# A change to a kernel

A Trainium2 kernel in raw Bass. Each change is traced through the code before it is run; then its result is given, and at the end why.

## The inputs

From the reference program:

~~~python
D_MODEL = 1024
BATCH = 1
SEQ = 1024
DEPTH = 1
DEC_BATCH = 8
DEC_SEQ = 4
PAST_LEN = 256
PAGE_SIZE = 128
MIX_WIDTH = D_MODEL
M_HEADS = 4
M_HEAD_DIM = MIX_WIDTH // 2 // M_HEADS
M_WIDTH = M_HEADS * M_HEAD_DIM
M_CHUNK = 64
A_HEADS = 8
A_HEAD_DIM = (MIX_WIDTH - M_WIDTH) // A_HEADS
A_WIDTH = A_HEADS * A_HEAD_DIM
IDX_HEADS = 8
IDX_DIM = 64
TOPK_MAX = 256
Q_BLOCK = 128
ROPE_THETA = 500000.0
ROT_FRACTION = 4
D_FF = -(-8 * D_MODEL // (3 * 256)) * 256
ALPHA = (2 * DEPTH) ** 0.25
BETA = (8 * DEPTH) ** -0.25
LN_EPS = 1e-5
IN_SPLITS = (M_WIDTH, M_WIDTH, M_WIDTH, M_WIDTH, M_HEADS, M_HEADS,
             A_WIDTH, A_WIDTH, A_WIDTH,
             IDX_HEADS * IDX_DIM, IDX_DIM, IDX_HEADS)
IN_DIM = sum(IN_SPLITS)
kernel_name = "hymba_mlstm_dsa_deepnorm_step"
_drawn_inputs = setup_inputs
def setup_inputs(seed: int = 0) -> dict:
    key = jax.random.key(seed)
    ks = jax.random.split(key, 24)
    n_pages = PAST_LEN // PAGE_SIZE
    n_used = DEC_BATCH * n_pages
    n_pool = n_used + n_used // 4
    nrm = lambda k, shape, scale: jax.random.normal(k, shape, jnp.float32) * scale
    f_bias = jnp.linspace(3.0, 6.0, M_HEADS, dtype=jnp.float32)
    b_gate = jnp.concatenate([nrm(ks[10], (DEPTH, M_HEADS), 0.1),
                              f_bias[None, :] + nrm(ks[11], (DEPTH, M_HEADS), 0.1)], axis=-1)
    return {
        "x_prompt": nrm(ks[0], (BATCH, SEQ, D_MODEL), 1.0),
        "x_sample": nrm(ks[1], (DEC_BATCH, DEC_SEQ, D_MODEL), 1.0),
        "cache_k": nrm(ks[2], (DEPTH, n_pool, PAGE_SIZE, A_HEADS, A_HEAD_DIM), 1.0),
        "cache_v": nrm(ks[3], (DEPTH, n_pool, PAGE_SIZE, A_HEADS, A_HEAD_DIM), 1.0),
        "cache_kidx": nrm(ks[4], (DEPTH, n_pool, PAGE_SIZE, IDX_DIM), 1.0),
        "state_C": nrm(ks[5], (DEPTH, DEC_BATCH, M_HEADS, M_HEAD_DIM, M_HEAD_DIM), 0.1),
        "state_n": nrm(ks[6], (DEPTH, DEC_BATCH, M_HEADS, M_HEAD_DIM), 0.1),
        "state_m": nrm(ks[7], (DEPTH, DEC_BATCH, M_HEADS), 1.0),
        "page_table": jax.random.permutation(ks[8], n_pool)[:n_used].reshape(DEC_BATCH, n_pages).astype(jnp.int32),
        "w_in": nrm(ks[9], (DEPTH, D_MODEL, IN_DIM), D_MODEL ** -0.5),
        "b_gate": b_gate,
        "w_out": nrm(ks[12], (DEPTH, MIX_WIDTH, D_MODEL), MIX_WIDTH ** -0.5 * BETA),
        "ln1_g": 1.0 + nrm(ks[13], (DEPTH, D_MODEL), 0.05),
        "ln1_b": nrm(ks[14], (DEPTH, D_MODEL), 0.02),
        "w_gate": nrm(ks[15], (DEPTH, D_MODEL, D_FF), D_MODEL ** -0.5),
        "w_up": nrm(ks[16], (DEPTH, D_MODEL, D_FF), D_MODEL ** -0.5),
        "w_down": nrm(ks[17], (DEPTH, D_FF, D_MODEL), D_FF ** -0.5 * BETA),
        "ln2_g": 1.0 + nrm(ks[18], (DEPTH, D_MODEL), 0.05),
        "ln2_b": nrm(ks[19], (DEPTH, D_MODEL), 0.02),
    }
def setup_inputs(seed=0):
    import zlib
    import numpy as np
    out = dict(_drawn_inputs(seed))
    spreads = {}
    factors = {'ln1_b': 2.748, 'ln2_b': 2.846}
    for name, (base, spread) in spreads.items():
        noise = np.random.default_rng([zlib.crc32(name.encode()), seed]).standard_normal(out[name].shape)
        drawn = base * np.exp(spread * noise) if base else spread * noise
        out[name] = __import__('jax').numpy.asarray(drawn.astype(out[name].dtype))
    for name, factor in factors.items():
        out[name] = (out[name] * factor).astype(out[name].dtype)
    return out
~~~

## The kernel

This version passes the check below. Parts that the changes do not touch are left out, as marked.

~~~python
import concourse.bass as bass
from concourse import mybir
from contextlib import ExitStack
F32 = mybir.dt.float32
F32R = mybir.dt.float32r
BF16 = mybir.dt.bfloat16
U8 = mybir.dt.uint8
I32 = mybir.dt.int32
ALU = mybir.AluOpType
ACT = mybir.ActivationFunctionType
P = 128
D = 1024
KD = D // P
SEQ = 1024
NB, NT = 8, 4
SMP = NB * NT
T = SEQ + SMP
TILES = SEQ // P + 1
LAST = TILES - 1
CH = T // 3
MH = 4
AH, AD = 8, 64
AW = AH * AD
PAGES = 2
PAST = PAGES * P
SC_W = PAST + SMP
# ... lines 27 to 29 left out
ALPHA = 2 ** 0.25
# ... lines 31 to 39 left out
FIRST_SPARSE = TOPK // P
def rows(i):
    return SMP if i == LAST else P
def build(nc, x_prompt, x_sample, cache_k, cache_v, cache_kidx, state_C, state_n, state_m, page_table,
# ... lines 44 to 49 left out
    with ctx:
        def sem(name):
            return ctx.enter_context(nc.semaphore(name))
# ... lines 53 to 55 left out
        def put(name, word, n, dt=F32):
            return nc.alloc_sbuf_tensor_at(name, [P, n], dt, offset=arena_base + 4 * word)[:, :]
# ... lines 58 to 81 left out
        scd = take(SC_W, "sample_scores")
# ... lines 83 to 96 left out
        moT = iqT
# ... lines 98 to 103 left out
        score, at = {}, 0
# ... lines 105 to 135 left out
        chosen_flat, chosen, at = put("chosen", kiT_at, sum(widths[FIRST_SPARSE:]), U8), {}, 0
# ... lines 137 to 141 left out
        v_tm = take(TILES * AW, "v").rearrange("p (i n) -> p i n", n=AW)
# ... lines 143 to 167 left out
        late = []
        def tm_jobs(g, u, turned):
            out = []
            for i in range(TILES):
                out.append(("tm", g, u, i))
                if late:
                    out.append(late.pop(0))
                elif turned and i >= 2:
                    out.append(("tr", g, u, i - 2))
            done = sum(j[:3] == ("tr", g, u) for j in out)
            late.extend([("tr", g, u, i) for i in range(done, TILES)] if turned else [])
            return out
        jobs, first_unit = [], tm_jobs("iq", 0, True)
        for i in range(TILES):
            jobs += [("xT", i, 0), ("xT", i, 1)]
            if i >= 2:
                jobs += first_unit[:2]
                first_unit = first_unit[2:]
        jobs += first_unit + tm_jobs("iq", 1, True)
        for c in range(3):
            jobs += [("ikf", c)] + ([late.pop(0)] if late else [])
        between = [("tm", "av", u, i) for u in range(2) for i in range(TILES)]
        for job in tm_jobs("ik", 0, True):
            jobs.append(job)
            if job[0] == "tm":
                jobs.append(between.pop(0))
        for i in range(FIRST_SPARSE, TILES - 1):
            for h in range(0, AH, 2):
# ... lines 196 to 205 stand in the diff
            jobs += [("fm", g, m, c) for m in range(4) for c in range(3)]
        pos = {job: n for n, job in enumerate(jobs)}
        fm_no = {job: n for n, job in enumerate(j for j in jobs if j[0] == "fm")}
        unit_end = {}
        for n, j in enumerate(jobs):
            if j[0] == "tm" and j[1] != "ik":
                unit_end[unit_no[j[1], j[2]]] = n
            elif j[0] == "fm":
                unit_end[unit_no[j[1], j[2] // 2]] = n
        staged = [j for j in jobs if j[0] == "tm"]
        stage_no = {j: s for s, j in enumerate(staged)}
        rope_jobs = [j for j in staged if j[1] in ("iq", "ik", "ak", "aq")]
        rope_no = {j: r for r, j in enumerate(rope_jobs)}
        store_jobs = [j for j in staged if j[1] in ("ik", "ak", "av", "mv")]
# ... lines 220 to 223 left out
        idx_jobs = [j for j in jobs if j[0] == "idx"]
        idx_no = {j: r for r, j in enumerate(idx_jobs)}
        turned_into = dict(iq=iqT, ik=kiT, ak=kT, aq=qT)
        def tile_cols(i):
            return slice(i * P, i * P + rows(i))
# ... lines 229 to 231 left out
        spread_inv = take(AW, "row_sums_spread")
        kraw_at = top[0]
        kraw = take(2 * PAGES * AW, "key_pages").rearrange("p (s j n) -> p s j n", s=2, j=PAGES)
# ... lines 235 to 240 left out
        sample_end = top[0]
        vpage = [flat[:, 0:4 * PAGES * AW].rearrange("p (b j n) -> p b j n", b=4, j=PAGES)
# ... lines 243 to 247 left out
        PAIRS = AH // 2
        steps2 = [(i, p) for i in reversed(range(LAST)) for p in range(PAIRS)]
        order = {i: LAST - 1 - i for i in range(LAST)}
        N2 = len(steps2)
        WIDE = sum(widths[i] > 512 for i, p in steps2)
        chunks = [-(-widths[i] // 512) for i, p in steps2]
        turns = [[(e, c) for e in range(2) for c in range(chunks[n])] for n in range(N2)]
        units_before = [0] * (N2 + 1)
        turns_before = [0] * (N2 + 1)
        for n, (i, p) in enumerate(steps2):
            units_before[n + 1] = units_before[n] + 2 * chunks[n]
            turns_before[n + 1] = turns_before[n] + len(turns[n]) + (p == PAIRS - 1)
        def ahead(n):
            return n + 1 if n + 1 < WIDE else min(n + 2, N2 - 1)
        def slot_owner(n):
            return n - 2 if n < WIDE else max(n - 4, WIDE - 2 + (n - WIDE) // 2)
# ... lines 264 to 273 stand in the diff
            return dense01[:, 0:P] if i == 0 else dense01[:, P:3 * P]
        v_loaded = sem("v_loaded")
        dense_ready = sem("dense_ready")
# ... lines 277 to 279 left out
        def pe_attention(pe):
            pe.wait_ge(freed, len(jobs))
            def scores(n):
                i, p = steps2[n]
                for c in range(chunks[n]):
# ... lines 285 to 288 left out
                    for e in range(2):
                        pe.matmul(PS[(u + e) % 4][:, 0:wd], qT[64 * e:64 * e + 64, p, tile_cols(i)],
                                  kT[64 * e:64 * e + 64, p, 512 * c:512 * c + wd], start=True, stop=True)\
                            .then_inc(att_scores, 1)
            def turn(n):
                i, p = steps2[n]
                for k, (e, c) in enumerate(turns[n]):
# ... lines 296 to 317 left out
            def values(n):
                i, p = steps2[n]
                if n == 0:
                    pe.wait_ge(v_loaded, 16 * TILES)
                done = turns_before[n] + len(turns[n])
                pe.wait_ge(att_left, act_turns(done))
                pe.wait_ge(att_right, done - act_turns(done))
                if p == 0 and order[i]:
                    pe.wait_ge(att_scaled, order[i])
                for j in range(i + 1):
                    for e in range(2):
                        h = 2 * p + e
                        mm = pe.matmul(PS[7][64 * e:64 * e + 64, p * P:(p + 1) * P], v_tm[:, j, h * AD:(h + 1) * AD],
                                       probT[:, n % 2, e, j, :], start=(j == 0), stop=(j == i),
                                       skip_group_check=True, tile_position=(0, 64 * e))
                mm.then_inc(att_values, 1)
            scores(0)
            sent = 0
            for n in range(N2 + 1):
# ... lines 337 to 345 stand in the diff
                dve.wait_ge(stored[s], 16 * seen[s])
            dve.memset(dense01[:, P:2 * P], 0.0).then_inc(dense_ready, 1)
            dve.tensor_scalar(dense01[:, 0:P], causal, -1.0, None, ALU.mult).then_inc(dense_ready, 1)
            dve.tensor_scalar(dense01[:, 2 * P:3 * P], causal, -1.0, None, ALU.mult).then_inc(dense_ready, 1)
# ... lines 350 to 352 left out
            def mask(n):
                i, p = steps2[n]
                if n >= 2:
                    dve.wait_ge(att_turned, turns_before[slot_owner(n)] + len(turns[slot_owner(n)]))
                if n >= 4:
                    dve.wait_ge(att_exp, 2 * (n - 3))
                for c in range(chunks[n]):
                    wd = min(512, widths[i] - 512 * c)
                    for e in range(2):
# ... lines 362 to 365 left out
                        dve.tensor_tensor_reduce(weights_slot(n, e)[:, 512 * c:512 * c + wd], PS[u % 4][:, 0:wd],
                                                 mask_of(i)[:, 512 * c:512 * c + wd], 1.0,
                                                 lows[:, n % 4, e, 0:1] if c else 3e38, ALU.add, ALU.min,
                                                 lows[:, n % 4, e, c:c + 1]).then_inc(att_masked, 1)
            def take_turned(n):
                i, p = steps2[n]
                for k, (e, c) in enumerate(turns[n]):
# ... lines 373 to 417 left out
        def act_attention(act):
# ... lines 419 to 429 left out
            def take_turned(n):
# ... lines 431 to 441 left out
                if p == PAIRS - 1:
# ... lines 443 to 457 left out
        def sp_attention(sp):
            sp.wait_ge(filled, len(jobs))
            sp.wait_ge(masks_done, n_sparse)
            for i in range(TILES):
                r = rows(i)
                src = v_prompt[0, 0, i * P:(i + 1) * P].rearrange("t h n -> t (h n)") if i < LAST else \
# ... lines 464 to 490 stand in the diff
        def sp_samples(sp):
            for b in (3, 2, 1, 0):
                i = min(i for i in score if sum(widths[FIRST_SPARSE:i + 1]) > b * PAGES * AW)
                sp.wait_ge(att_masked, units_before[PAIRS * (order[i] + 1)])
# ... lines 495 to 511 stand in the diff
                            pe.wait_ge((smp_kact, smp_kdve)[(n - T_RING) % 2], (n - T_RING) // 2 + 1)
                        for q in range(4):
                            mm = pe.transpose(PS[n % T_RING][:, q * P:(q + 1) * P], key_pages(b, j)[:, q * P:(q + 1) * P], ident)
                        mm.then_inc(smp_kT, 1)
# ... lines 516 to 527 left out
            def turn(g):
# ... lines 529 to 531 left out
                for j in range(PAGES):
                    pe.transpose(PS[3][:, j * P:(j + 1) * P], prob_s[:, g, j * P:(j + 1) * P], ident)
                pe.transpose(PS[3][0:SMP, PAGES * P:3 * P], prob_s[:, g, PAST:SC_W], ident).then_inc(smp_turned, 1)
            def values(g):
                o = PS[6 + g]
                pe.wait_ge(smp_put, g + 1)
                pe.wait_ge(vpage_in[g], 16 * PAGES * GB)
                for j in range(PAGES):
                    for b4 in range(GB):
                        cols = slice(32 * b4, 32 * b4 + 32)
                        pe.matmul(o[cols, :], probT_s[:, g, j, cols], vpage[g][:, b4, j, :], start=(j == 0), stop=False,
                                  skip_group_check=True, tile_position=(0, 32 * b4))
                pe.matmul(o, probT_s[0:SMP, g, 2, :], v_tm[0:SMP, LAST, :], start=False, stop=True, skip_group_check=True)\
                    .then_inc(smp_values, 1)
# ... lines 546 to 574 left out
        def act_samples(act):
            def pages(g):
                for n in range(GB * PAGES * g, GB * PAGES * (g + 1), 2):
                    act.wait_ge(smp_kT, n + 1)
# ... lines 579 to 605 left out
        def dve_samples(dve):
            def pages(g):
                for n in range(GB * PAGES * g + 1, GB * PAGES * (g + 1), 2):
                    dve.wait_ge(smp_kT, n + 1)
# ... lines 610 to 612 left out
            def bias(g):
# ... lines 614 to 616 left out
                dve.tensor_scalar(soft[:, g, 1:2], soft[:, g, 0:1], -(AD ** -0.5), None, ALU.mult).then_inc(smp_mask, 1)
            def norm(g):
# ... lines 619 to 621 left out
                dve.tensor_scalar(prob_s[:, g, :], prob_s[:, g, :], soft[:, g, 3:4], None, ALU.mult).then_inc(smp_norm, 1)
            def take(g):
                dve.wait_ge(smp_oT, g + 1)
                for e in range(2):
                    lo, at = 64 * e, 3 * 512 + NT * e
# ... lines 627 to 643 left out
        VE = P + 1
        top[0] = sample_end
        mvx = take(TILES * MH * VE, "mv_and_one").rearrange("p (i h n) -> p i h n", i=TILES, h=MH)
# ... lines 647 to 696 left out
        def sp_rows(sp):
            sp.wait_ge(row_step, 3 + NB)
            sp.dma_start(m_prompt[0, 0, :].rearrange("(h n) -> h n", n=1), m_row[:, SEQ - 1:SEQ]).then_inc(m_stored, 16)
            sp.dma_start(m_sample[0].rearrange("b h -> h b"),
# ... lines 701 to 709 stand in the diff
        def sp_mlstm(sp):
# ... lines 711 to 716 stand in the diff
            sp.wait_ge(c_stored, 16 * MH)
            sp.wait_ge(m_stored, 32)
            sp.wait_ge(n_copied, 1)
# ... lines 720 to 727 left out
        def dve_rows(dve):
# ... lines 729 to 735 left out
            dve.scalar_tensor_tensor(out=b_row, in0=lf, scalar=-1.0, in1=lf, op0=ALU.mult, op1=ALU.max)\
# ... lines 737 to 741 left out
            dve.tensor_tensor_scan(b_row, not_first, lf, 0.0, ALU.mult, ALU.add)
            dve.tensor_tensor_scan(m_row[:, 0:SEQ], lf[:, 0:SEQ], ig[:, 0:SEQ], 0.0, ALU.add, ALU.max)\
                .then_inc(row_step, 1)
            dve.wait_ge(m_in, 16)
            for b in range(NB):
                c = slice(SEQ + NT * b, SEQ + NT * b + NT)
                dve.tensor_tensor_scan(m_row[:, c], lf[:, c], ig[:, c], m_prev[0:MH, LAST + b:LAST + b + 1],
                                       ALU.add, ALU.max).then_inc(row_step, 1)
# ... lines 750 to 794 left out
        def pe_mlstm(pe):
# ... lines 796 to 853 left out
            def outputs(n, e):
# ... lines 855 to 863 left out
                for i in range(2):
                    h = 2 * e + i
                    o = PS[4 + e][0:r, i * VE:(i + 1) * VE]
                    mm = pe.matmul(o, st[0:r, n % 2, h, 0:r], mvx[0:r, c, h, :], start=True, stop=(c == 0),
# ... lines 868 to 872 left out
                    elif c:
                        mm = pe.matmul(o, qg[:, h, tile_cols(c)], state[:, h, (c - 1) % 2, :], start=False, stop=True,
                                       skip_group_check=True)
                mm.then_inc(o_ps, 1)
            def back(n):
# ... lines 878 to 880 left out
                if n:
                    pe.wait_ge(gated, n)
                for h in range(MH):
# ... lines 884 to 890 stand in the diff
            for part in range(2):
                if part == 0:
                    pe.wait_ge(a_put, 1)
# ... lines 894 to 981 left out
        def pool_mlstm(pool):
            pool.wait_ge(filled, len(jobs))
            pool.wait_ge(att_values, N2)
            pool.wait_ge(smp_values, 2)
            pool.memset(mvx[:, :, :, P], 1.0).then_inc(ones_set, 1)
# ... lines 987 to 989 left out
            pool.wait_ge(mv_loaded, 16 * TILES)
            pool.wait_ge(wt_done, 1)
            pool.wait_ge(ones_set, 4)
            for h in range(MH):
# ... lines 994 to 996 left out
                pool.tensor_tensor(vblk[0:SMP, h % 2], mvx[0:SMP, LAST, h, :].unsqueeze(1).to_broadcast([SMP, NB, VE]),
                                   w.unsqueeze(2).to_broadcast([SMP, NB, VE]), ALU.mult).then_inc(vblk_done, 1)
        def dve_mlstm(dve):
            def take_arguments(n, h, j):
                dve.wait_ge(spread_ps, n + 1)
                w = wt[:, h, 512 * j:512 * j + 512].rearrange("p (c t) -> p c t", t=P)
                dve.tensor_tensor(w, spread_bank(n).rearrange("p (c t) -> p c t", t=P),
                                  causal_t.unsqueeze(1).to_broadcast([P, 4, P]), ALU.add).then_inc(spread_taken, 1)
            def take_decays(n, h, j):
                dve.wait_ge(spread_ps, n + 1)
                dve.tensor_copy(gl[:, h, 4 * j:4 * j + 4], spread_bank(n).rearrange("p (c t) -> p c t", t=P)[:, :, P - 1])
                dve.tensor_tensor(qg[:, h, 512 * j:512 * j + 512], spread_bank(n), mq[:, h, 512 * j:512 * j + 512], ALU.mult)\
                    .then_inc(spread_taken, 1)
# ... lines 1010 to 1016 stand in the diff
                for h in range(MH):
                    q = qblk[:, h, :].rearrange("p (b n) -> p b n", n=SMP + NT)[:, :, 0:NT]
                    dve.tensor_tensor(q, g[:, h, :].rearrange("p (b t) -> p b t", t=NT),
                                      mq[:, h, SEQ:T].rearrange("p (b t) -> p b t", t=NT), ALU.mult)
                dve.tensor_copy(gls, g).then_inc(spread_taken, 1)
            def weigh(n):
# ... lines 1023 to 1028 left out
                dve.tensor_tensor(st[0:r, n % 2, :, 0:r], PS[0][0:r, :].rearrange("p (h n) -> p h n", h=MH)[:, :, 0:r],
                                  wt[0:r, :, tile_cols(c)], ALU.mult).then_inc(st_done, 1)
# ... lines 1031 to 1055 left out
            def denominator(n):
# ... lines 1057 to 1064 left out
                dve.scalar_tensor_tensor(out=first, in0=d, scalar=-1.0, in1=em, op0=ALU.mult, op1=ALU.max)\
# ... lines 1066 to 1070 left out
            def gate(n):
# ... lines 1072 to 1074 left out
                dve.tensor_tensor(mq[:, :, tile_cols(c)], PS[6].rearrange("p (h n) -> p h n", h=MH)[:, :, 0:r],
                                  moT[:, :, tile_cols(c)], ALU.mult).then_inc(gated, 1)
            take_samples()
            for h in range(MH):
                take_arguments(spread_no(0, h, 0), h, 0)
            for h in range(MH):
                take_decays(spread_no(1, h, 0), h, 0)
# ... lines 1082 to 1087 stand in the diff
                if n < MH:
                    take_arguments(spread_no(0, n, 1), n, 1)
                    carry_samples(n, 0)
# ... lines 1091 to 1123 left out
        y_acc = put("y_acc", 768, KD * T).rearrange("p (k t) -> p k t", t=T)
# ... lines 1125 to 1155 left out
        x1_hi, x1_lo, x1_scaled = sem("x1_hi"), sem("x1_lo"), sem("x1_scaled")
        y_stored = sem("y_stored")
        MD = D // P
# ... lines 1159 to 1186 left out
        def pe_product(pe, h, i, between=None):
# ... lines 1188 to 1244 left out
        def dve_out(dve):
            nm = norms["first"]
            def add(h, i):
                r, m = rows(i), h * TILES + i
                x = x_tm[i][0:r, 512 * h:512 * h + 512]
                dve.wait_ge(x_back[i >= 4], 16 * 4 if i < 4 else 16 * (TILES - 4))
                dve.wait_ge(y_ps, m + 1)
                dve.scalar_tensor_tensor(out=x, in0=x, scalar=float(ALPHA), in1=product_bank(m)[0:r, :], op0=ALU.mult,
                                         op1=ALU.add).then_inc(added, 1)
                dve.wait_ge(added, m + 1)
                dve.bn_stats(stats[0:r, i, 6 * h:6 * h + 6], x).then_inc(col_stat, 1)
            def spread_of(i):
# ... lines 1257 to 1260 left out
                dve.tensor_scalar(rstd[0:r, i:i + 1], moments[0:r, i, 1:2], float(EPS), None, ALU.add).then_inc(nm["var_in"], 1)
            def centre(i):
# ... lines 1263 to 1266 left out
                dve.tensor_scalar(x, x, moments[0:r, i, 0:1], rstd[0:r, i:i + 1], ALU.subtract, ALU.mult)\
                    .then_inc(nm["centred"], 1)
            def high_of(i):
                for g in range(2):
                    dve.wait_ge(nm["nput"], 2 * i + g + 1)
                    dve.tensor_copy(xs[:, 0, 4 * g:4 * g + 4, tile_cols(i)], y_acc[:, 4 * g:4 * g + 4, tile_cols(i)])\
# ... lines 1273 to 1275 left out
            for i in range(TILES):
                add(0, i)
                if i < 2:
                    mix_low(dve, LOW_BY_DVE[i + 2], mix_lo_dve)
            for i in range(TILES):
                add(1, i)
                spread_of(i)
                if i >= 2:
                    high_of(i - 2)
                centre(i)
# ... lines 1286 to 1296 stand in the diff
            r = rows(i)
            pe.wait_ge(nm["centred"], i + 1)
            if n >= 2:
# ... lines 1300 to 1304 left out
        def act_x1(act):
# ... lines 1306 to 1309 left out
            def put_turned(i):
                for n in (2 * i, 2 * i + 1):
                    act.wait_ge(nm["nT"], n + 1)
                    for k in range(4):
                        m = 4 * (n % 2) + k
                        a = act.activation(y_acc[:, m, tile_cols(i)], PS[6 + n % 2][:, k * P:k * P + rows(i)], ACT.Identity,
# ... lines 1316 to 1343 left out
        def pe_down(pe, g, s, n, d, c):
            pe.wait_ge(d_added, g * (3 * MD) + (n + 1))
# ... lines 1346 to 1351 left out
        def dve_add(dve, g, n, d, c):
            y = y_acc[:, d, c * CH:(c + 1) * CH]
            dve.wait_ge(d_ps, g * (3 * MD) + (3 * MD + n + 1))
            dve.tensor_tensor(y, y, PS[6 + n % 2][:, 0:CH], ALU.add).then_inc(d_added, 1)
        def pe_ffn(pe):
            def gate(g, u, first=False):
                pe.wait_ge(g_lo, g * 2 + (u + 2))
                for c in range(3):
                    ahead = []
                    if first:
                        pe.wait_ge(x1_lo, 2 * NEEDS[c])
# ... lines 1363 to 1395 left out
        def act_ffn(act):
# ... lines 1397 to 1402 left out
            def high_down(g):
                act.wait_ge(wd_in, g * 16 + 16)
                act.wait_ge(d_ps, g * (3 * MD) + 3 * MD)
# ... lines 1406 to 1411 left out
                high_down(g)
                gates_(g, 1)
            with act.Fori(0, GROUPS - 1) as g:
# ... lines 1415 to 1446 stand in the diff
            body(GROUPS - 2, 1)
            body(GROUPS - 1, 0)
        def pool_ffn(pool):
# ... lines 1450 to 1469 left out
        def pe_y(pe):
# ... lines 1471 to 1473 left out
            def turn(c):
                pe.wait_ge(d_added, 3 * MD * LAST_GROUP + (2 + MD * (c + 1)))
# ... lines 1476 to 1506 left out
        def dve_y(dve):
# ... lines 1508 to 1510 left out
            def stat(c):
# ... lines 1512 to 1527 left out
                dve.tensor_scalar(rstd[:, t], moments[:, t, 1], float(EPS), None, ALU.add).then_inc(nm["var_in"], 1)
# ... lines 1529 to 1532 left out
                for i in BATCHES[c]:
                    dve.scalar_tensor_tensor(out=moments[:, i, 0:1], in0=moments[:, i, 0:1], scalar=-1.0,
                                             in1=rstd[:, i:i + 1], op0=ALU.mult, op1=ALU.mult).then_inc(nm["shift"], 1)
            def scale(c):
                dve.wait_ge(nm["gb_in"], 32)
                for i in BATCHES[c]:
                    y = y_tm[i][0:rows(i), :]
                    dve.wait_ge(nm["centred"], i + 1)
                    dve.tensor_tensor(y, y, gain[0:rows(i), :], ALU.mult).then_inc(nm["gained"], 1)
                    if i in BY_DVE:
                        dve.wait_ge(nm["gained"], i + 1)
                        dve.tensor_tensor(y, y, bias_[0:rows(i), :], ALU.add).then_inc(dve_normed, 1)
# ... lines 1545 to 1553 left out
        def pool_y(pool):
            nm = norms["second"]
            for i in range(BY_DVE.start):
                pool.wait_ge(nm["gained"], i + 1)
                y = y_tm[i][0:rows(i), :]
                pool.tensor_tensor(y, y, bias_[0:rows(i), :], ALU.add).then_inc(nm["normed"], 1)
        def sp_phase5(sp):
# ... lines 1561 to 1563 left out
            sp.wait_ge(d_ps, 3 * MD * GROUPS)
# ... lines 1565 to 1588 left out
        def dve_phase5(dve):
            dve.sem_inc(h_made, 3)
            dve.sem_inc(d_added, 2)
            dve_out(dve)
            dve_ffn(dve)
# ... lines 1594 to 1601 stand in the diff
            sp_phase5(sp)
        def pe_rest(pe):
            pe_attention(pe)
# ... lines 1605 to 1607 left out
            pe.sem_inc(d_ps, 3 * MD)
# ... lines 1609 to 1627 left out
        def _(sp):
            sp.dma_start(sq, c_square).then_inc(square_in, 16)
            def load_x(i):
                if i >= 3:
                    sp.wait_ge(filled, pos["xT", i - 3, 1] + 1)
# ... lines 1633 to 1635 left out
            def load_w(n):
                g, u = units[n]
                if n:
                    sp.wait_ge(w_lo, n)
                if n == 4:
                    sp.wait_ge(filled, pos[idx_jobs[-1]] + 1)
                sp.dma_start(wraw[n >= 4], win[:, :, col[g] + HALF * u:col[g] + HALF * (u + 1)]).then_inc(w_in_s, 16)
# ... lines 1643 to 1666 left out
            def store(g, u, i):
                j = ("tm", g, u, i)
                s = stage_no[j] % STG
                if g in ("ak", "ik"):
                    sp.wait_ge(roped, rope_no[j] + 1)
                else:
                    sp.wait_ge(freed, pos[j] + 1)
                smp, prm = dict(ak=(k_sample, k_prompt), av=(v_sample, v_prompt), ik=(kidx_sample, kidx_prompt),
                                mv=(None, None))[g]
                if g == "mv":
                    dst = mv_dram[i * P:i * P + rows(i), :]
# ... lines 1678 to 1690 left out
                    store(g, u, i)
            load_w(3)
            sp.wait_ge(freed, pos["ikf", 2] + 1)
            for w in range(2):
                sp.dma_start(gates[0:MH, w, :], gates[IDX_D + MH * w:IDX_D + MH * w + MH, 0, :]).then_inc(gates_in, 16)
            for job in staged:
                if job[1] in ("ik", "av"):
                    store(*job[1:])
                if job == ("tm", "ik", 0, LAST):
                    sp.dma_start(iw_dram, iw[0:SMP, LAST, :]).then_inc(wcol_in, 16)
                    sp.wait_ge(wcol_in, 16)
                    for b in range(NB):
# ... lines 1703 to 1705 left out
            for n in range(2, len(units)):
                g, u = units[n]
                if 6 <= n + 2 < len(units):
                    load_w(n + 2)
                if g in ("ak", "mv"):
                    store_all(g, u)
                if n == 3:
                    load_w(4)
                    load_w(5)
                if g in ("mk", "mq", "mo"):
                    for m in range(2 * u, 2 * u + 2):
                        for c in range(3):
                            f = fm_no["fm", g, m, c]
                            sp.wait_ge(freed, pos["fm", g, m, c] + 1)
                            sp.dma_start(fm_dram[("mk", "mq", "mo").index(g), m, :, c * CH:(c + 1) * CH],
# ... lines 1721 to 1727 left out
        def _(pe):
            pe.wait_ge(square_in, 16)
            for n, job in enumerate(jobs):
                kind = job[0]
                bank = PS[n % RING]
                if n >= RING:
                    pe.wait_ge(freed, n - RING + 1)
                    if jobs[n - RING][0] == "xT":
                        _, i, j = jobs[n - RING]
# ... lines 1737 to 1745 left out
                elif kind == "tm":
                    _, g, u, i = job
                    if g == "ik":
                        pe.wait_ge(freed, pos["ikf", 2] + 1)
# ... lines 1750 to 1767 left out
                elif kind == "tr":
                    _, g, u, i = job
                    r = rows(i)
                    pe.wait_ge(roped, rope_no["tm", g, u, i] + 1)
# ... lines 1772 to 1774 left out
                elif kind == "idx":
                    _, i, h, c = job
                    wd = min(512, widths[i] - 512 * c)
                    if h == 0 and c == 0:
                        pe.wait_ge(freed, pos["tr", "ik", 0, i] + 1)
# ... lines 1780 to 1782 left out
                elif kind == "kxT":
                    _, q = job
                    if q == 0:
                        pe.wait_ge(kix_in, 2 * 16 * NB * PAGES)
                    for j in range(4):
                        mm = pe.transpose(bank[:, j * P:(j + 1) * P], kix[:, 4 * q + j, :], ident)
                elif kind == "idxd":
                    _, g = job
                    pe.wait_ge(freed, pos["kxT", 3] + 1)
# ... lines 1792 to 1800 left out
                elif kind == "scd":
                    pe.wait_ge(freed, pos["idxd", 1] + 1)
# ... lines 1803 to 1818 left out
        def _(act):
            def high(n):
                act.wait_ge(w_in_s, 16 * (n + 1))
                if n >= 2:
                    act.wait_ge(filled, unit_end[n - 2] + 1)
# ... lines 1824 to 1830 stand in the diff
                    high(unit)
                    if unit == 1:
                        act.wait_ge(wsm_in, 48)
# ... lines 1834 to 1840 left out
                if kind == "tm":
                    _, g, u, i = job
                    s = stage_no[job]
                    if s >= STG:
                        last = staged[s - STG]
                        if last[1] in ("iq", "ik", "ak", "aq"):
                            act.wait_ge(filled, pos[("tr",) + last[1:]] + 1)
# ... lines 1848 to 1852 left out
                if kind == "xT":
                    _, i, j = job
                    out = act.activation(xs1[:, 0, 4 * j:4 * j + 4, tile_cols(i)],
# ... lines 1856 to 1875 left out
                elif kind == "tr":
# ... lines 1877 to 1880 left out
                    else:
                        if g == "ak":
                            act.wait_ge(w_lo, 4)
                        if g == "aq" and i == 0:
                            act.wait_ge(filled, pos["idxd", 1] + 1)
# ... lines 1886 to 1920 left out
        def _(pool):
# ... lines 1922 to 1924 left out
            def rope_tile(job):
# ... lines 1926 to 1932 left out
                pool.wait_ge(freed, pos[job] + 1)
# ... lines 1934 to 1937 left out
                pool.tensor_tensor(t[:, :, 24:32], s[:, :, 0:8], sin[:, :, 8:16], ALU.mult).then_inc(rope_step, 1)
                pool.wait_ge(rope_step, steps + 1)
                pool.tensor_tensor(s[:, :, 0:16], t[:, :, 0:16], t[:, :, 16:32], ALU.add).then_inc(roped, 1)
# ... lines 1941 to 1949 left out
                rope_tile(("tm", "iq", 0, i))
# ... lines 1951 to 1969 left out
        def _(dve):
# ... lines 1971 to 1979 left out
            for job in idx_jobs:
# ... lines 1981 to 1984 left out
                dve.wait_ge(freed, pos[job] + 1)
                src = relu[:, r % 4, 0:wd]
                w = iw[:, i, h:h + 1]
                if h == 0:
                    dve.tensor_scalar(score[i][:, cols], src, w, None, ALU.mult).then_inc(scored, 1)
                else:
                    dve.wait_ge(scored, idx_no["idx", i, h - 1, c] + 1)
                    dve.scalar_tensor_tensor(out=score[i][:, cols], in0=src, scalar=w, in1=score[i][:, cols],
                                             op0=ALU.mult, op1=ALU.add).then_inc(scored, 1)
                if h == AH - 1 and 512 * c + wd == widths[i]:
                    dve.wait_ge(scored, r + 1)
                    diag = score[i][:, widths[i] - P:widths[i]]
                    dve.tensor_tensor(diag, diag, causal, ALU.add).then_inc(causal_done, 1)
            dve.wait_ge(causal_done, n_sparse)
            dve.wait_ge(freed, pos["scd",] + 1)
            sd, m8d = scd[0:SMP, :], m8[0:SMP, 24:32]
            dve.tensor_tensor(sd[:, PAST:SC_W], sd[:, PAST:SC_W], new_mask, ALU.add).then_inc(topk_step, 1)
# ... lines 2002 to 2041 left out
            dve.tensor_scalar(count, count, -1.0, float(TOPK), ALU.mult, ALU.add).then_inc(topk_step, 1)
            step += 1
            dve.wait_ge(topk_step, step)
            for n, i in enumerate(sparse):
# ... lines 2046 to 2048 left out
                dve.tensor_tensor_scan(run, same, same, 0.0, ALU.add, ALU.bypass).then_inc(topk_step, 1)
# ... lines 2050 to 2057 left out
                dve.tensor_scalar(x, x, -NEG, None, ALU.mult).then_inc(masks_done, 1)
# ... lines 2059 to 2067 left out
            dve.tensor_scalar(sd, sd, -2e38, NEG, ALU.is_gt, ALU.mult).then_inc(masks_done, 1)
# ... lines 2069 to 2075 left out
def shape_constants():
# ... lines 2077 to 2088 left out
    pos = np.zeros((TILES, P), f)
    pos[:LAST] = np.arange(SEQ).reshape(LAST, P)
    pos[LAST] = PAST + r % NT
# ... lines 2092 to 2125 left out
~~~

## The check

Each version is built for the chip and then run in the instruction-level simulator with its race detector on. The run must end, and the outputs must be finite and agree with the reference within bounds. A version can fail by a data race, a semaphore race, a deadlock, NaN or inf, wrong values, a read of memory that it has not written, or a refusal by the build. The simulator fills memory that was never written with NaN and refuses most reads of bytes that still belong to an earlier tile.

## Change 1, to the kernel above

~~~diff
--- before.py
+++ after.py
@@ -196,10 +196,11 @@
                 for c in range(-(-widths[i] // 512)):
                     jobs += [("idx", i, h + e, c) for e in range(2)]
                 jobs += [late.pop(0)] if late else []
-                if between and (h == 2 or i >= 5 and h == 6):
+                if len(between) > 3 and h == 4:
                     jobs.append(between.pop(0))
-        assert not between and not late
-        jobs += [("kxT", q) for q in range(4)] + [("idxd", g) for g in range(2)] + [("scd",)]
+        assert len(between) == 3 and not late
+        jobs += [("kxT", q) for q in range(4)] + between[0:1] + [("idxd", 0)] + between[1:2] + [("idxd", 1)]
+        jobs += between[2:3] + [("scd",)]
         for g in ("ak", "aq", "mv"):
             jobs += tm_jobs(g, 0, g in ("ak", "aq")) + tm_jobs(g, 1, g in ("ak", "aq"))
         for g in ("mk", "mq", "mo"):
@@ -264,10 +265,13 @@
         def weights_slot(n, e):
             at = 2048 * (n % 2) + 1024 * e if n < WIDE else 1024 * (n % 4) + 512 * e
             return masked[:, at:at + (1024 if n < WIDE else 512)]
+        by_act = []
+        for n, (i, p) in enumerate(steps2):
+            by_act += [k >= len(turns[n]) // 2 for k in range(len(turns[n]))] + [True] * (p == PAIRS - 1)
         def turned_by_act(t):
-            return t % 2 == 0
+            return by_act[t]
         def act_turns(t):
-            return (t + 1) // 2
+            return sum(by_act[:t])
         def mask_of(i):
             if i >= FIRST_SPARSE:
                 return score[i]
@@ -337,9 +341,11 @@
                 while n < N2 and sent < ahead(n):
                     sent += 1
                     scores(sent)
+                if n and n < WIDE:
+                    values(n - 1)
                 if n < N2:
                     turn(n)
-                if n:
+                if n >= WIDE:
                     values(n - 1)
         def dve_attention(dve):
             for s in range(STG):
@@ -464,27 +470,27 @@
                     v_sample[0].rearrange("b t h n -> (b t) (h n)")
                 sp.dma_start(v_tm[0:r, i, :], src).then_inc(v_loaded, 16)
             sp_mlstm_loads(sp)
-        kpage_in = [sem(f"kpage_in{s}") for s in range(4)]
+        kpage_in = [sem(f"kpage_in{s}") for s in range(3)]
         vpage_in = [sem(f"vpage_in{g}") for g in range(2)]
-        mv_loaded, fm_loaded = sem("mv_loaded"), sem("fm_loaded")
+        mv_loaded, fm_loaded, mo_loaded = sem("mv_loaded"), sem("fm_loaded"), sem("mo_loaded")
         smp_kT, smp_kact, smp_kdve = sem("smp_kT"), sem("smp_kact"), sem("smp_kdve")
         smp_mask, smp_scores, smp_exp, smp_norm = sem("smp_mask"), sem("smp_scores"), sem("smp_exp"), sem("smp_norm")
         smp_turned, smp_put, smp_values, smp_out = sem("smp_turned"), sem("smp_put"), sem("smp_values"), sem("smp_out")
         smp_oT, smp_step, smp_done = sem("smp_oT"), sem("smp_step"), sem("smp_done")
         GB = NB // 2
         T_RING = 3
-        def key_slot(b):
-            return b % 2 if b < 2 or b >= 6 else b // 2 + 1
+        EARLY = 6
+        more_keys = put("more_key_pages", sample_end, 4 * PAGES * AW).rearrange("p (b j n) -> p b j n", b=4, j=PAGES)
+        def key_part(b):
+            return max(b // 2 - 1, 0)
         def key_pages(b, j):
-            return kraw[:, b % 2, j, :] if key_slot(b) < 2 else v_tm[:, 2 * (b - 2) + j, :]
+            return kraw[:, b, j, :] if b < 2 else more_keys[:, b - 2, j, :] if b < EARLY else v_tm[:, PAGES * (b - EARLY) + j, :]
         def load_page(sp, cache, b, j, dst, done):
             page = sp.value_load(ptab[0:1, b * PAGES + j:b * PAGES + j + 1], min_val=0, max_val=cache.shape[1] - 1)
             sp.dma_start(dst, cache[0, bass.ds(page, 1)].rearrange("a p h n -> (a p) (h n)")).then_inc(done, 16)
         def load_keys(sp, b):
-            if b >= 6:
-                sp.wait_ge(smp_kT, PAGES * (b - 6 + 1))
             for j in range(PAGES):
-                load_page(sp, cache_k, b, j, key_pages(b, j), kpage_in[key_slot(b)])
+                load_page(sp, cache_k, b, j, key_pages(b, j), kpage_in[key_part(b)])
         def load_values(sp, b):
             for j in range(PAGES):
                 load_page(sp, cache_v, b, j, vpage[b // GB][:, b % GB, j, :], vpage_in[b // GB])
@@ -495,17 +501,18 @@
                 load_values(sp, b)
             sp.wait_ge(att_scores, units_before[N2])
             sp.wait_ge(att_values, N2)
-            for b in range(2, 6):
+            for b in range(EARLY, NB):
                 load_keys(sp, b)
             for b in range(GB, NB):
                 load_values(sp, b)
-            sp.dma_start(moT, fm_dram[2].rearrange("m p t -> p m t")).then_inc(fm_loaded, 16)
-            load_keys(sp, 6)
-            load_keys(sp, 7)
+            sp.wait_ge(smp_kT, PAGES * EARLY)
+            for i in range(TILES):
+                sp.dma_start(mvx[0:rows(i), i, :, 0:P],
+                             mv_dram[i * P:i * P + rows(i), :].rearrange("t (h n) -> t h n", h=MH)).then_inc(mv_loaded, 16)
         def pe_samples(pe):
             def pages(g):
                 for b in range(GB * g, GB * g + GB):
-                    pe.wait_ge(kpage_in[key_slot(b)], 16 * PAGES * (1 if b < 2 else 2))
+                    pe.wait_ge(kpage_in[key_part(b)], 16 * PAGES * (4 if b < 4 else 2))
                     for j in range(PAGES):
                         n = PAGES * b + j
                         if n >= T_RING:
@@ -701,9 +708,6 @@
                          m_row[:, SEQ:T].rearrange("h (b t) -> h b t", b=NB)[:, :, NT - 1],
                          allow_slow_non_contiguous=True).then_inc(m_stored, 16)
         def sp_mlstm_loads(sp):
-            for i in range(TILES):
-                sp.dma_start(mvx[0:rows(i), i, :, 0:P],
-                             mv_dram[i * P:i * P + rows(i), :].rearrange("t (h n) -> t h n", h=MH)).then_inc(mv_loaded, 16)
             for n, dst in enumerate((mkT, mq)):
                 sp.dma_start(dst, fm_dram[n].rearrange("m p t -> p m t")).then_inc(fm_loaded, 16)
             sp.dma_start(n_rows[0:NB * MH, :], state_n[0].rearrange("b h d -> (b h) d")).then_inc(nst_in, 16)
@@ -711,6 +715,7 @@
             sp.wait_ge(smp_values, 1)
             for h in range(MH):
                 sp.dma_start(cn[:, h, :, 0:P], state_C[0, :, h].rearrange("b d e -> d b e")).then_inc(c_in, 16)
+            sp.dma_start(moT, fm_dram[2].rearrange("m p t -> p m t")).then_inc(mo_loaded, 16)
             for h in range(MH):
                 sp.wait_ge(cn_done, NB * (h + 1))
                 sp.dma_start(C_sample[0, :, h].rearrange("b d e -> d b e"), cn[:, h, :, 0:P]).then_inc(c_stored, 16)
@@ -884,7 +889,7 @@
                     mm = pe.transpose(PS[6][:, h * P:h * P + r], htm[0:r, n % 2, h, :], ident[0:r, 0:r])
                 mm.then_inc(h_ps, 1)
             pe.wait_ge(mv_loaded, 16 * TILES)
-            pe.wait_ge(fm_loaded, 16 * 3)
+            pe.wait_ge(fm_loaded, 16 * 2)
             pe.wait_ge(ones_set, 4)
             pe.wait_ge(row_act, 3)
             spread_samples()
@@ -1010,7 +1015,7 @@
             def take_samples():
                 dve.wait_ge(spread_ps, 1)
                 dve.wait_ge(ones_set, 2)
-                dve.wait_ge(fm_loaded, 16 * 3)
+                dve.wait_ge(fm_loaded, 16 * 2)
                 b = PS[7][0:SMP, 0:MH * SMP].rearrange("p (h t) -> p h t", h=MH)
                 dve.tensor_tensor(wt[0:SMP, :, SEQ:T], b, new_mask_t.unsqueeze(1).to_broadcast([SMP, MH, SMP]), ALU.add)
                 g = PS[7][:, MH * SMP:2 * MH * SMP].rearrange("p (h t) -> p h t", h=MH)
@@ -1082,6 +1087,7 @@
             dve.wait_ge(a_put, 1)
             weigh(0)
             denominator(0)
+            dve.wait_ge(mo_loaded, 16)
             for n in range(CK):
                 if n + 1 < CK:
                     weigh(n + 1)
@@ -1286,11 +1292,21 @@
             high_of(TILES - 2)
             high_of(TILES - 1)
         def pool_x1(pool):
-            for n in range(2 * TILES):
+            def low_of(n):
                 i, g = divmod(n, 2)
                 hi, lo = (xs[:, s, 4 * g:4 * g + 4, tile_cols(i)] for s in range(2))
                 pool.wait_ge(x1_hi, n + 1)
                 pool.tensor_tensor(lo, y_acc[:, 4 * g:4 * g + 4, tile_cols(i)], hi.bitcast(F32), ALU.subtract).then_inc(x1_lo, 1)
+            def scaled(n):
+                i, g = divmod(n, 2)
+                x = y_acc[:, 4 * g:4 * g + 4, tile_cols(i)]
+                pool.wait_ge(x1_lo, n + 1)
+                pool.tensor_scalar(x, x, float(ALPHA), None, ALU.mult).then_inc(x1_scaled, 1)
+            for n in range(2 * TILES):
+                low_of(n)
+                if n:
+                    scaled(n - 1)
+            scaled(2 * TILES - 1)
         def pe_x1(pe, n):
             nm = norms["first"]
             i, g = divmod(n, 2)
@@ -1415,32 +1431,34 @@
                 body(g)
             body(GROUPS - 1, True)
         def dve_ffn(dve):
-            def hide(g, u, s):
-                for c in range(3):
+            def hide(g, u, s, parts=range(3), between=None):
+                for c in parts:
                     n = 3 * u + c
                     slot, cols = 2 * s + u, slice(c * CH, (c + 1) * CH)
                     dve.wait_ge(silu_done, g * 6 + (n + 1))
                     if n or not isinstance(g, int) or g:
                         dve.wait_ge(h_lo2, g * 6 + n)
                     dve.tensor_tensor(hidden, silu[:, n % 2, :], PS[2 * c + 1][:, 0:CH], ALU.mult).then_inc(h_made, 1)
+                    if between:
+                        between(0)
                     dve.wait_ge(h_made, g * 6 + (3 + n + 1))
                     dve.tensor_copy(hs[:, slot, 0, cols], hidden).then_inc(h_hi2, 1)
+                    if between:
+                        between(1)
                     dve.wait_ge(h_hi2, g * 6 + (n + 1))
                     dve.tensor_tensor(hs[:, slot, 1, cols], hidden, hs[:, slot, 0, cols].bitcast(F32), ALU.subtract)\
                         .then_inc(h_lo2, 1)
-            def add(g):
-                for d in range(MD):
-                    for c in range(3):
-                        dve_add(dve, g, 3 * d + c, d, c)
+            def add(g, n):
+                dve_add(dve, g, n, n // 3, n % 3)
             def body(g, s):
-                hide(g, 0, s)
-                add(g - 1)
+                hide(g, 0, s, range(2))
+                hide(g, 0, s, range(2, 3), lambda n: add(g - 1, n))
+                for n in range(2, 3 * MD):
+                    add(g - 1, n)
                 hide(g, 1, s)
             hide(0, 0, 0)
-            dve.wait_ge(x1_lo, 2 * TILES)
-            dve.tensor_scalar(y_acc, y_acc, float(ALPHA), None, ALU.mult).then_inc(x1_scaled, 1)
             hide(0, 1, 0)
-            dve.wait_ge(x1_scaled, 1)
+            dve.wait_ge(x1_scaled, 2 * TILES)
             with dve.Fori(0, (GROUPS - 3) // 2) as j:
                 body(j * 2 + 1, 1)
                 body(j * 2 + 2, 0)
@@ -1594,8 +1612,8 @@
             dve_y(dve)
         def sp_rest(sp):
             sp_attention(sp)
-            load_keys(sp, 0)
-            load_keys(sp, 1)
+            for b in range(EARLY):
+                load_keys(sp, b)
             sp_samples(sp)
             sp_rows(sp)
             sp_mlstm(sp)
@@ -1824,7 +1842,7 @@
                 act.activation(wsplit[n % 2][:, 0], wraw[n >= 4], ACT.Copy).then_inc(w_hi, 1)
             high_before = {6: [0], pos["tm", "iq", 0, 6]: [1]}
             for n in range(2, len(units)):
-                at = {4: pos["kxT", 0], 5: pos["tm", "ak", 0, 3]}.get(n, unit_end[n - 2] + 1)
+                at = {4: pos["idxd", 1], 5: pos["tm", "ak", 0, 3]}.get(n, unit_end[n - 2] + 1)
                 high_before.setdefault(at, []).append(n)
             for n, job in enumerate(jobs):
                 for unit in high_before.get(n, ()):
~~~

### Trace

1. Hunks in order.
   - Hunk 1: the job list. Three `av` tiles leave the `idx` region and go among `idxd`/`scd`; this moves `pos`, `PS[n % RING]` banks and `freed`/`filled` counts.
   - Hunk 2: `turned_by_act`/`act_turns` come from the list `by_act`; touches `att_left`/`att_right`.
   - Hunk 3: `values(n - 1)` precedes `turn(n)` while `0 < n < WIDE`.
   - Hunk 4: `kpage_in` shrinks to 3, `mo_loaded` is new, and `more_keys` is placed at `sample_end`.
   - Hunk 5: `sp_samples` loads keys 6 and 7, then `mvx`, after `smp_kT`. PE waits use `key_part`.
   - Hunks 6 to 10: `mvx` loads leave `sp_mlstm_loads`, the `moT` load moves to `sp_mlstm`, `fm_loaded` waits become 32, DVE waits `mo_loaded`.
   - Hunk 11: Pool scales `y_acc`, with `x1_scaled` counting to 18.
   - Hunk 12: `dve_ffn` interleaves adds into `hide`.
   - Hunk 13: `sp_rest` loads keys 0 to 5.
   - Hunk 14: `high(4)` moves from `pos["kxT", 0]` to `pos["idxd", 1]`.

2. Does the new list meet its assert? `between` starts with 2 × 9 = 18 `av` tiles. The nine `tm` jobs of `ik` pop nine. `FIRST_SPARSE` is TOPK // 128. With TOPK at `TOPK_MAX` = 256, i runs 2 to 7. At h == 4 each pops one while more than 3 remain: 9, 8, 7, 6, 5, 4 pop, leaving 3. The rest is `("tm","av",1,6)`, `("tm","av",1,7)`, `("tm","av",1,8)`. The assert holds.

3. The order now is kxT 0 to 3, av(1,6), idxd 0, av(1,7), idxd 1, av(1,8), scd. So `pos["tm","av",1,8] = pos["idxd",1] + 1`. Before the change all `av` tiles preceded kxT 0.

4. Who now waits across this order? The ScalarE loop runs `for unit in high_before.get(n, ()): high(unit)` before it handles job n. With `4: pos["idxd", 1]`, ScalarE calls `high(4)` before evacuating idxd 1. `high(4)` issues `act.wait_ge(w_in_s, 16 * (n + 1))`, a wait for 80. Its other wait is `filled` for `unit_end[2]`. Loads 0 to 3 give only 64, so `load_w(4)` must have been issued and finished.

5. Where does SP issue `load_w(4)`? It runs `load_w(3)`, then the gate loads, then `for job in staged:` with `if job[1] in ("ik", "av"): store(*job[1:])`. Only afterwards comes `for n in range(2, len(units))`. At n = 2, `6 <= n + 2` is false. At n = 3 it calls `load_w(4)`. SP is one instruction stream, so a wait inside the `staged` loop holds every later load.

6. What does the last `av` store need? `store("av", 1, 8)` takes the `else` branch: `sp.wait_ge(freed, pos[j] + 1)`, which is `freed >= pos["idxd",1] + 2`. Both idxd 1 and av(1,8) must be freed. The `tm` branch of the ScalarE loop waits for staging slots, so that stream stages av(1,8), at a trip after the one where `high(4)` stands. The increment of `freed` itself is in left-out lines. The printed consumers fit it: Pool's `rope_tile` waits `freed` before reading a staged tile, and DVE waits `freed` before reading `relu`.

7. The cycle follows. ScalarE at n = pos["idxd",1] waits for `w_in_s` 80. That needs SP's `load_w(4)`, which follows the store of av(1,8). That store waits for `freed` past av(1,8), which ScalarE reaches only after its wait.
   Could SP have issued the load sooner? Lines 1643 to 1666 and 1703 to 1705 are left out. A `load_w(4)` in the former would stand before `load_w(3)`, and inside it `if n == 4` waits for the last `idx` job, so the printed call at n = 3 is the one that counts.
   In the earlier list, `high(4)` stood at kxT 0, with every `av` tile already handled, so the store could pass. The Trainium skill's hang page names an unsatisfiable set of semaphore waits as a usual cause, and this is one on every schedule.

8. Is unit 4 truly `ak` 0? The `ak` branch has `act.wait_ge(w_lo, 4)`, unit 5's split stands at `pos["tm","ak",0,3]`, and unit 4 alone gets the extra wait on `idx_jobs[-1]`. Units 0 to 3 are therefore `iq` and `av`. Whatever the name, step 5 depends only on the index 4.

9. Attention hunks: `by_act[t]` gets one entry per turn plus one per last pair, the same count as `turns_before`, and `act_turns` is its prefix sum. An early `values(n - 1)` needs turns of n - 1, already issued on PE; the left-out takers fix the rest. Nothing printed closes a cycle.

10. Sample keys: part 0 has four b × 2 pages = 128, matching `16 * PAGES * 4`; parts 1 and 2 have 64 each. `more_keys` is 4096 words at `sample_end`; `mvx` is 9 × 4 × 129 = 4644 words at the same place. The new `mvx` loads wait `smp_kT` 12, after the twelve page transposes of b < 6 have completed, so the overwrite is ordered. Keys 6 and 7 go to `v_tm` tiles 0 to 3 after `att_values` N2, leaving tile LAST intact for `values(g)`.

11. `moT`: `gate` reads it after `dve.wait_ge(mo_loaded, 16)`, placed before the loop over CK. `fm_loaded` keeps two loads, so 32 is exact.

12. `x1`: `scaled(n)` waits `x1_lo` n + 1, which follows `x1_hi` n + 1, so both readers of that block have finished before it is scaled in place. The total is 2 × 9 = 18, matching DVE's wait. In `hide` with parts `range(2, 3)`, `between` adds n = 0 and 1, and the loop does 2 to 23; all 24 are covered.

13. Weighing: steps 9 to 12 show no printed fault. Step 7 occurs in the projection phase, before attention, and does not depend on timing. ScalarE, SP and then PE, through the `freed` ring, stop for ever. The forecast is a deadlock; the remaining doubt lies in the left-out `freed` increments.

Verdict before the run: it deadlocks (chance of passing: 5 in 100).

### Result

The version deadlocked.

~~~text
DeadlockException: Deadlock detected!
simulate(): machine quiescent with 7 timeline(s) still parked — deadlock:
  Core 0: ACT waits for SP, SP waits for ACT.
  The program has branches, so an instruction said to be still to come may never run.
  Core 0: ACT is stuck at I-10555 (EventSemaphore, just before kernel.py:1842): w_in (Sem106) is 64 and must be >= 80. SP I-304 (DMACopy, kernel.py:1660) would add 16, but comes 2 instructions after I-301, where SP is stuck; 11 more instructions would add to it.
  Core 0: SP is stuck at I-301 (DMACopy, kernel.py:1706): freed (Sem122) is 177 and must be >= 179. ACT I-10558 (Activation, kernel.py:1925) would add 1, but comes 2 instructions after I-10555, where ACT is stuck; 128 more instructions would add to it.
  Core 0: PL is stuck at I-12020 (TensorTensor, kernel.py:1963): w_hi (Sem107) is 4 and must be >= 5. ACT I-10556 (Activation, kernel.py:1842) would add 1, but comes 1 instruction after I-10555, where ACT is stuck; 11 more instructions would add to it.
  Core 0: PE is stuck at I-2620 (EventSemaphore, just before kernel.py:1823): freed (Sem122) is 177 and must be >= 178. ACT I-10558 (Activation, kernel.py:1925) would add 1, but comes 2 instructions after I-10555, where ACT is stuck; 128 more instructions would add to it.
  Core 0: DVE is stuck at I-12764 (TensorTensor, kernel.py:2019): freed (Sem122) is 177 and must be >= 180. ACT I-10558 (Activation, kernel.py:1925) would add 1, but comes 2 instructions after I-10555, where ACT is stuck; 128 more instructions would add to it.
~~~

## Trying a fix

Step 7 found this cycle. ACT's `high(4)` needs w_in 80 but sees 64; SP's store needs freed 179 but sees 177. A repair must put `high(4)` after av(1,8) and before `ak` uses unit 4. `("scd",)` is the first such job.

~~~diff
--- before.py
+++ after.py
@@ -1843,5 +1843,5 @@
             high_before = {6: [0], pos["tm", "iq", 0, 6]: [1]}
             for n in range(2, len(units)):
-                at = {4: pos["idxd", 1], 5: pos["tm", "ak", 0, 3]}.get(n, unit_end[n - 2] + 1)
+                at = {4: pos["scd",], 5: pos["tm", "ak", 0, 3]}.get(n, unit_end[n - 2] + 1)
                 high_before.setdefault(at, []).append(n)
             for n, job in enumerate(jobs):
~~~

Before ScalarE reaches `high(4)`, idxd 1 and av(1,8) have been handled, so `freed` can reach 179. The store passes and SP issues `load_w(4)`, whose own waits concern earlier work. Pool then has `w_hi` 5 before the first `ak` tile. The split buffer keeps its `unit_end[2]` wait. The main risk is a second fault that the deadlock hid, in the attention, sample or feed-forward hunks, where many waits are left out. Chance of passing: 80 in 100.

The patched version passed the check.

The run confirms that `pos["scd",]` breaks the cycle and that nothing else in the change fails the check; no hunk was tested alone, and the patched version was not run on a chip. The patch gives up the place that the change chose: unit 4's split now comes two jobs later, after idxd 1 and av(1,8). The sentence above that a repair must put `high(4)` after av(1,8) is too strict: SP could instead issue `load_w(4)` inside `for job in staged:`, before the store of av(1,8). That order rests on left-out lines.

## Why change 1 failed

A wait that cannot be met without an increment that itself comes after the wait, directly or through other queues, never ends, on any schedule; the rule comes from the code and the message. A chip would hang too (not run).

The trace in hindsight. The forecast was right. Steps 3 to 7 decided it.

One slip, likely, in step 13: PE stops "through the `freed` ring". PE needs 178, which fits `pe.wait_ge(freed, pos["idxd", 1] + 1)` in the `scd` branch; RING is not printed.

Step 6 rested on left-out `freed` increments; the message settles that ScalarE's I-10558 adds one. Step 7 named only some of the left-out lines where an earlier load could stand; SP's I-304 is the next add, 2 instructions after I-301. Step 2's TOPK and step 8's unit names were inferred. The patched version's pass agrees with steps 9 to 12, which found no printed fault in the other hunks.

To carry over. When jobs are reordered or an engine's load-dependent step is moved, list for each wait the queue that issues its producer, and check every wait standing earlier on that queue, since a store there may need a job that comes after the waiting one.
